# A change to a kernel

A Trainium2 kernel in raw Bass. Each change is traced through the code before it is run; then its result is given, and at the end why.

## The inputs

From the reference program:

~~~python
D_MODEL = 1024
BATCH = 1
SEQ = 512
DEPTH = 1
CHUNK = 64
LEFT_CHUNKS = 8
BAND = LEFT_CHUNKS + 1
EPS = 1e-5
D_FF = 2816
SSD_HEADS = 16
SSD_HEAD_DIM = 64
SSD_INNER = SSD_HEADS * SSD_HEAD_DIM
SSD_GROUPS = 2
SSD_STATE = 128
CONV_WIDTH = 4
CONV_DIM = SSD_INNER + 2 * SSD_GROUPS * SSD_STATE
ATT_HEADS = 8
ATT_HEAD_DIM = 64
ATT_INNER = ATT_HEADS * ATT_HEAD_DIM
MAX_REL = 256
MIX_WIDTH = SSD_INNER + ATT_INNER
PROJ_DIM = SSD_INNER + CONV_DIM + SSD_HEADS + 3 * ATT_INNER
DEPTH_2 = 2
PLE_DIM = 256
N_A_LAYERS = DEPTH_2 // 2
N_B_LAYERS = DEPTH_2 - N_A_LAYERS
GDN_HEADS = 8
GDN_HEAD_DIM = 128
GDN_WIDTH = GDN_HEADS * GDN_HEAD_DIM
GDN_CHUNK = 64
SB_HEADS = 8
SB_HEAD_DIM = 128
SB_WIDTH = SB_HEADS * SB_HEAD_DIM
SB_BLOCK = 128
FFN_HIDDEN = -(-8 * D_MODEL // (3 * 256)) * 256
EPS_2 = 1e-6
_drawn_inputs = setup_inputs
def setup_inputs(seed=0):
    out = dict(first_inputs(seed))
    for name, value in second_inputs(seed + 1).items():
        if name != "x":
            out[name + "_2"] = value
    return out
def setup_inputs(seed=0):
    import zlib
    import numpy as np
    out = dict(_drawn_inputs(seed))
    spreads = {}
    factors = {'ffn1_norm': 3.893,
     'ssd_norm': 3.308,
     'rel_bias': 8.0,
     'ffn2_norm': 6.852,
     'ln_mix_2': 3.123,
     'ln_ffn_2': 3.433,
     'ln_ple_2': 8.0,
     'gdn_norm_2': 5.903,
     'kv_norm_2': 5.655,
     'k_norm_2': 8.0,
     'sb_q_norm_2': 8.0}
    for name, (base, spread) in spreads.items():
        noise = np.random.default_rng([zlib.crc32(name.encode()), seed]).standard_normal(out[name].shape)
        drawn = base * np.exp(spread * noise) if base else spread * noise
        out[name] = __import__('jax').numpy.asarray(drawn.astype(out[name].dtype))
    for name, factor in factors.items():
        out[name] = (out[name] * factor).astype(out[name].dtype)
    return out
~~~

## The kernel

This version passes the check below. Parts that the changes do not touch are left out, as marked.

~~~python
from contextlib import ExitStack, contextmanager
import numpy as np
import concourse.bass as bass
from concourse import mybir
F32, F32R = mybir.dt.float32, mybir.dt.float32r
ALU, ACT, AX = mybir.AluOpType, mybir.ActivationFunctionType, mybir.AxisListType
P = 128
T = 512
NB = T // P
D = 1024
DK = D // P
D_FF = 2816
# ... lines 13 to 20 left out
W_SLOTS, RAW_SLOTS = 4, 2
# ... lines 22 to 25 left out
    plan, at = {}, 0
# ... lines 27 to 36 left out
MASKS = ["ident", "ones", "upper", "strict", "neg_tri", "neg_ones"] + [f"merge{b}" for b in LEVELS]
# ... lines 38 to 46 left out
        self.bank = 0
# ... lines 48 to 53 left out
        self.mids = 0
# ... lines 55 to 60 left out
        at = (self.unit, self.bank, self.group)
# ... lines 62 to 67 left out
        at = (self.unit, self.bank, self.group, self.prev_bank, self.squares)
# ... lines 69 to 74 left out
def each(eng, count, body, first=0, begin=0):
    at, end = begin + first, begin + count
# ... lines 77 to 96 left out
FILLS = ((("gate", 0), ("gate", 1), ("gate", 2)), (("gate", 3), ("gate", 4), ("out", 0, 0)),
         (("gate", 5), ("out", 1, 0), ("gate", 6)), (("gate", 7), ("out", 0, 1), ("out", 1, 1)))
AT_MIXER3 = AT_MIXER2 + 41 + FFN_UNITS + 10
SB_FILLS = ((("v", 0), ("v", 1)), (("v", 2), ("v", 3)), (("out", 0, 0), ("out", 1, 0)), (("out", 0, 1), ("out", 1, 1)))
# ... lines 101 to 117 left out
class Chain:
    def __init__(self, eng, sem):
        self.eng, self.sem, self.n, self.turn = eng, sem, 0, 0
    def step(self, ins):
        ins.then_inc(self.sem, 1)
        self.n += 1
    def wait(self):
        self.eng.wait_ge(self.sem, self.turn + self.n)
    def link(self, ins):
        self.step(ins)
        self.wait()
# ... lines 129 to 136 left out
def build(nc, units, x_t, p_t, vectors, constants, rel_table, out_t):
    base = (nc.sbuf_base + 31) // 32 * 32
    limit = nc.sbuf_usable_end
    KB = 1024
    def place(name, at, shape, dtype=F32):
        size = int(np.prod(shape[1:])) * 4
        assert base + at + size <= limit, (name, base + at + size, limit)
        return nc.alloc_sbuf_tensor_at(name, shape, dtype, offset=base + at)
    with ExitStack() as ctx:
        def sem(name):
            return ctx.enter_context(nc.semaphore(name))
# ... lines 148 to 153 left out
        mid_hi = place("mid_hi", 88 * KB, [P, 12, T], F32R)
        mid_lo = place("mid_lo", 112 * KB, [P, 12, T], F32R)
# ... lines 156 to 162 left out
        XG, MID_HI, MID_LO = 56 * KB, 88 * KB, 112 * KB
        M = 152 * KB
        mask = {name: const[:, i, :] for i, name in enumerate(MASKS)}
        ident, ones = mask["ident"], mask["ones"]
# ... lines 167 to 212 left out
        for n_, name in enumerate(("eg", "ao", "em", "at", "tt", "tm", "kb", "vb", "qkt", "kd")):
            gw[name] = [place(f"{name}{j}", MID_HI + (4 * n_ + 2 * j) * KB, [P, NB, P]) for j in range(2)]
        gw["dm"] = [place(f"dm{j}", MID_HI + (44 + 2 * j) * KB, [P, NB, P]) for j in range(2)]
        g_st = [place(f"g_st{j}", 138 * KB + j * 512, [P, P]) for j in range(2)]
        o_sq = [place(f"o_sq{j}", MID_HI + (40 + 2 * j) * KB, [P, T]) for j in range(2)]
        gate_at = (140 * KB, 142 * KB, M + 51 * KB + 256, M + 53 * KB + 256)
        gate2 = [place(f"gate2_{n_}", at, [P, T]) for n_, at in enumerate(gate_at)]
        k3 = place("k3", M, [P, 8, T])
        v3 = place("v3", M + 16 * KB, [P, NB, D])
# ... lines 222 to 227 stand in the diff
        ones_r = place("ones_r", M + 54 * KB, [P, P], F32R)
        n_rs3 = place("n_rs3", MID_LO + 16 * KB, [P, 4, T])
        ps = ctx.enter_context(nc.psum_tensor("ps", [P, 8, T], F32))
        s_const = sem("constants_loaded")
        s_const2 = sem("masks_loaded")
# ... lines 233 to 248 left out
        s_mhi = sem("mid_hi_ready")
        s_mlo = sem("mid_lo_ready")
# ... lines 251 to 273 left out
        def pe_column_layer(pe, w, count, after_first=None, x_hi=x_hi, x_lo=x_lo, sum_after=0):
            n0, b0, g = w.column_layer(count)
# ... lines 276 to 291 left out
        def pe_square_half(pe, w, tiles, rhs, ready):
            n0, b0, g, prev, _ = w.square_layer(tiles // 2)
# ... lines 294 to 312 left out
        def wait_square(eng, layer, units_, m):
            n0, _, _, _, squares = layer
# ... lines 315 to 318 left out
        def act_round(act, i, n):
# ... lines 320 to 322 left out
            nc.scalar.activation(w_hi[:, n % W_SLOTS, :], raw[:, n % RAW_SLOTS, :], ACT.Copy).then_inc(s_whi, 1)
        def act_ahead(act, n0, i, j):
            act_round(act, i, n0 + j + AHEAD)
        def act_prep(act, w, tiles, gain, ready, squares=True, x_hi=x_hi):
            c = COL[gain][0] if gain else None
            for m in tiles:
# ... lines 329 to 331 left out
                if gain:
                    nc.scalar.activation(x_hi[:, m, :], h[:, m, :], ACT.Copy, scale=vec[:, c + m:c + m + 1]).then_inc(s_xhi, 1)
# ... lines 334 to 339 left out
                if gain == "final_mix":
# ... lines 341 to 343 left out
                    nc.scalar.activation(sq2[:, m % 2, :], h[:, m, :], ACT.Square, scale=vec[:, f:f + 1]).then_inc(s_sq2, 1)
        def dve_prep(dve, w, tiles, gain, squares=True, x_hi=x_hi, x_lo=x_lo):
            for m in tiles:
                if gain:
                    c = COL[gain][0] + m
                    dve.wait_ge(s_xhi, w.tiles + 1)
                    nc.vector.scalar_tensor_tensor(out=x_lo[:, m, :], in0=h[:, m, :], scalar=vec[:, c:c + 1],
                                                   in1=x_hi[:, m, :].bitcast(F32), op0=ALU.mult, op1=ALU.subtract).then_inc(s_xlo, 1)
# ... lines 352 to 367 left out
        def act_rstd(act, w, bank, eps):
            act.wait_ge(s_msum, w.norms + 1)
            nc.scalar.activation(rstd[:, :], ps[:, bank, :], ACT.Ln, bias=eps, scale=1.0 / D).then_inc(s_lnv, 1)
            act.wait_ge(s_lnv, w.norms + 1)
            nc.scalar.activation(rstd[:, :], rstd[:, :], ACT.Exp, scale=-0.5).then_inc(s_rstd, 1)
            w.norms += 1
        def pe_ffn(pe, w, sum_after=0):
            for half, tiles in enumerate(HALVES):
# ... lines 376 to 382 left out
                for side in range(2):
                    pe_square_half(pe, w, tiles, lambda k: (mid_hi[:, k, :], mid_lo[:, k, :]),
                                   lambda k: pe.wait_ge(s_mlo, mids + k + 1))
                w.mids += tiles
        def act_ffn(act, w, eps, gain, load_p=None, early=0):
            for half, tiles in enumerate(HALVES):
# ... lines 389 to 397 left out
                def body(i, j):
                    if j >= ahead:
                        act_ahead(act, n0, i, j)
                    pair, done = j // 2 % 2, i * 2 + j // 2
                    if j % 2 == 0:
                        act.wait_ge(s_free, i * 4 + (b0 + j + 5))
                        nc.scalar.activation(ff_gate[:, pair, :], ff_gate[:, pair, :], ACT.Silu).then_inc(s_act1, 1)
                    else:
                        act.wait_ge(s_prod, gated + done + 1)
                        nc.scalar.activation(tile_at(mid_hi, done), ff_up[:, pair, :], ACT.Copy).then_inc(s_mhi, 1)
                each(act, 2 * tiles, body, first=max(1, ahead))
                if half == 1 and load_p is not None:
                    act.wait_ge(s_p, 16 * (w.plo // 2 + 1))
                    for k in range(2):
                        nc.scalar.activation(mid_hi[:, 10 + k, :], p_f[:, k, :], ACT.Copy).then_inc(s_phi, 1)
# ... lines 413 to 421 left out
        def dve_ffn(dve, w, scale, gain, split_p=False):
            for half, tiles in enumerate(HALVES):
# ... lines 424 to 428 left out
                def body(i, j):
                    u, pair, done = i * 4 + j, j // 2 % 2, i * 2 + j // 2
                    dve.wait_ge(s_used, n0 + u + 1)
                    if j % 2 == 0:
                        nc.vector.tensor_tensor(ff_gate[:, pair, :], ps[:, 4 * g + j % 4, :], rstd[:, :], ALU.mult).then_inc(s_free, 1)
# ... lines 434 to 450 left out
        def dve_add_to_h(dve, w, units_, side, scale, gain, prep=True):
# ... lines 452 to 509 left out
        OFF = {0: 4, 1: 8, 2: 7}
        def pairs():
            return [(0, 0), (0, 1), (0, 2), (0, 3), (1, 1), (1, 2), (1, 3), (3, 3), (2, 2), (2, 3)]
        PAIR = {p_: n_ for n_, p_ in enumerate(pairs())}
# ... lines 514 to 521 left out
        def pe_mixer1(pe, w):
# ... lines 523 to 541 left out
            def scores(x):
                rows, p = slice(64 * (x % 2), 64 * (x % 2) + 64), x // 2
                if x:
                    pe.wait_ge(s_sfree, x)
                for ib in range(NB):
                    last = nc.tensor.matmul(score_bank(ib), qk[rows, p, ib * P:(ib + 1) * P], qk[rows, 4 + p, 0:(ib + 1) * P], start=True, stop=True)
                last.then_inc(s_scores, 1)
# ... lines 549 to 558 left out
            def values(p):
                pe.wait_ge(s_pt, 6 * p + 6)
                if p == 0:
                    pe.wait_ge(s_free, b0 + 17)
                else:
                    pe.wait_ge(s_mlo, mids + p)
                for a in range(NB):
                    first = PAIR[a, a]
                    for j in range(2):
                        x = 2 * p + j
                        last = nc.tensor.matmul(ps[64 * j:64 * j + 64, OUT1, a * P:T], v_tok[:, a, 64 * x:64 * x + 64],
                                                at_pt[j][:, first:first + NB - a, :], start=(a == 0), stop=(a == NB - 1))
                last.then_inc(s_o, 1)
            def group_products(g_):
# ... lines 573 to 578 left out
                for m in range(NB):
                    b_block = bc[:, g_, m * P:(m + 1) * P]
                    last = nc.tensor.matmul(ps[:, 0, m * P:(m + 1) * P], b_block, bc[:, 2 + g_, m * P:(m + 1) * P], start=True, stop=True)
                    if m < NB - 1:
                        bk, at = divmod(OFF[m] * P, T)
# ... lines 584 to 640 left out
            def take(stream, count):
                for _ in range(count):
                    next(stream)
# ... lines 644 to 765 left out
        def act_mixer1(act, w, gain):
# ... lines 767 to 773 left out
            def exps(x):
                j = x % 2
                act.wait_ge(s_max, x + 1)
                for ib in range(NB):
                    last = nc.scalar.activation(score_row(j, ib), score_row(j, ib), ACT.Exp,
                                                bias=at_stat[:, j, 0, ib:ib + 1], accum_out=at_stat[:, j, 1, ib:ib + 1])
# ... lines 780 to 800 left out
            def conv_silu(c):
                act.wait_ge(s_conv, c + 1)
                _, dest = conv_tile1(c)
# ... lines 804 to 829 left out
            def decays(x):
# ... lines 831 to 834 left out
                for a in range(NB - 1):
                    for ib in range(a + 1, NB):
                        nc.scalar.activation(decay[:, slot, OFF[a] + ib - a - 1, :], ps[:, bank, ib * P:(ib + 1) * P], ACT.Exp,
                                             bias=bias_c[:, PAIR[a, ib], x:x + 1])
# ... lines 839 to 881 left out
        def dve_mixer1(dve, w, ch, gain):
# ... lines 883 to 896 left out
            def scale(x):
# ... lines 898 to 923 left out
            for m in range(NB):
                cols = slice(m * P, (m + 1) * P)
# ... lines 926 to 975 left out
            def weights(x):
                dve.wait_ge(s_dec, x + 1)
                nc.vector.tensor_tensor(decay[:, x % 4, :, :], decay[:, x % 4, :, :], cb[:, x // 8, :, :], ALU.mult).then_inc(s_m, 1)
# ... lines 979 to 1068 left out
        def pool_mixer1(pool, w, split_to):
            n0, _, _ = w.column_layer(9)
# ... lines 1071 to 1082 left out
        s_nq = sem("qk_normed")
# ... lines 1084 to 1139 left out
        def fill_tasks(p):
            tasks, end = [], 0
# ... lines 1142 to 1146 left out
        TASKS_BEFORE = [sum(len(fill_tasks(q)) for q in range(p)) for p in range(5)]
        PARTS_BEFORE = [3 * sum(item[0] == "out" for q in range(p) for item in FILLS[q]) for p in range(5)]
        def level(p, n, j):
            return (p * 6 + n) * 2 + j + 1
        def step(p, c, j):
            return p * 6 + 2 * c + j + 1
# ... lines 1153 to 1158 left out
        def level_out(j, part, b, c=None, side=None):
            at, n_ = part * 2 * P + (c * 64 if c is not None else 0), 64 if c is not None else 2 * P
            rows = slice(0, P) if side is None else slice(64 * side, 64 * side + 64)
            return ps[rows, LEVEL[j], at:at + n_].rearrange("p (g b) -> p g b", b=b)
        def pe_fill(pe, w, p):
            first = w.unit + 3 * p
            for t, (end, n, item, m) in enumerate(fill_tasks(p)):
                task, unit = TASKS_BEFORE[p] + t, first + n
# ... lines 1167 to 1211 left out
        def pe_mixer2(pe, w):
# ... lines 1213 to 1226 left out
            def products_of_k(p, j):
                x = 2 * p + j
                pe.wait_ge(s_gkb, x + 1)
                for c in range(NB):
                    cols = slice(c * P, (c + 1) * P)
                    last = nc.tensor.matmul(ps[:, SETUP[j], cols], qk2[:, 8 + x, cols], o_sq[j][:, cols], start=True, stop=True)
                last.then_inc(s_gkk, 1)
            def products_of_q(p, j):
                x = 2 * p + j
                pe.wait_ge(s_gin, x + 1)
                for c in range(NB):
                    cols = slice(c * P, (c + 1) * P)
# ... lines 1239 to 1286 left out
            def spare(stream, point):
                for _ in range(PIECES[point]):
                    next(stream)
            for p in range(4):
                stream = pe_fill(pe, w, p)
# ... lines 1292 to 1302 left out
                for n in range(6):
# ... lines 1304 to 1318 left out
                    for j in range(2):
                        x = 2 * p + j
                        if n == 1:
# ... lines 1322 to 1325 left out
                            for c in range(NB):
                                cols = slice(c * P, (c + 1) * P)
                                last = nc.tensor.transpose(ps[:, MOVED[j], cols], v2[:, x, cols], ident)
                            last.then_inc(s_gvt, 1)
                        if n == 2:
                            pe.wait_ge(s_gvb, x + 1)
                            for c in range(NB):
                                cols = slice(c * P, (c + 1) * P)
# ... lines 1334 to 1354 left out
                for j in range(2):
# ... lines 1356 to 1358 left out
                    for c in range(NB):
                        cols = slice(c * P, (c + 1) * P)
# ... lines 1361 to 1367 left out
                for c in range(NB):
                    cols = slice(c * P, (c + 1) * P)
# ... lines 1370 to 1409 left out
        def act_mixer2(act, w, gain):
# ... lines 1411 to 1433 left out
            def norms(b):
# ... lines 1435 to 1437 left out
                scale = (128.0, 128.0 * EPS_2) if b < 2 else (1.0, EPS_2)
# ... lines 1439 to 1479 left out
            first = w.unit
# ... lines 1481 to 1492 left out
            for p in range(4):
                for n in range(6):
# ... lines 1495 to 1513 left out
                    for j in range(2):
# ... lines 1515 to 1524 left out
                        if n == 2:
                            act.wait_ge(s_gcb, 1)
                            act.wait_ge(s_gkt, x + 1)
                            for c in range(NB):
                                cols = slice(c * P, (c + 1) * P)
# ... lines 1530 to 1573 left out
        def dve_mixer2(dve, w, ch, gain):
# ... lines 1575 to 1616 left out
                nc.vector.tensor_tensor(wide(gw["at"][j]), ps[:, SETUP[j], :], wide(gw["dm"][j]), ALU.mult).then_inc(s_gin, 1)
# ... lines 1618 to 1626 left out
            for u in range(N_QKV):
# ... lines 1628 to 1651 left out
                if u == 4:
# ... lines 1653 to 1655 left out
                    for m in range(NB):
                        cols = slice(m * P, (m + 1) * P)
# ... lines 1658 to 1677 left out
            dve.wait_ge(s_nq, 16)
            first, mids = w.unit, w.mids
            def take(p, taken, pieces):
                for t, (end, n, item, m) in enumerate(fill_tasks(p)):
                    if t < taken or end > pieces:
                        continue
                    task, unit = TASKS_BEFORE[p] + t, first + 3 * p + n
                    bank = SPARE[task % 2]
                    if item[0] == "gate":
                        x = item[1]
                        if x >= 4:
                            dve.wait_ge(s_on, x - 3)
                        dve.wait_ge(s_used, unit + 1)
                        nc.vector.tensor_tensor(gate2[x % 4][:, :], ps[:, bank, :], rstd[:, :], ALU.mult).then_inc(s_fill[task % 2], 1)
                        dve.wait_ge(s_fill[task % 2], task // 2 + 1)
                        dve.sem_inc(s_gev, 1)
                    else:
                        if m < 3:
                            parts = PARTS_BEFORE[p] + 3 * sum(other[0] == "out" for other in FILLS[p][:n])
                            dve.wait_ge(s_part, parts + m + 1)
                        else:
                            dve.wait_ge(s_used, unit + 1)
                        tile = 4 * item[1] + m
                        nc.vector.tensor_tensor(h[:, tile, :], ps[:, bank, :], h[:, tile, :], ALU.add).then_inc(s_fill[task % 2], 1)
                    taken = t + 1
                return taken
# ... lines 1704 to 1710 left out
            def out_lo(p, j):
                x = 2 * p + j
                dve.wait_ge(s_mhi, mids + x + 1)
                nc.vector.tensor_tensor(mid2_lo[:, x, :], v2[:, x, :], mid2_hi[:, x, :].bitcast(F32), ALU.subtract).then_inc(s_mlo, 1)
# ... lines 1715 to 1722 left out
            for p in range(4):
                taken = take(p, 0, pieces_to("b"))
                for n in range(6):
# ... lines 1726 to 1729 left out
                    for j in range(2):
# ... lines 1731 to 1734 left out
                        nc.vector.tensor_tensor(upper_half, upper_half, level_out(j, 1, b), ALU.subtract).then_inc(s_gd, 1)
# ... lines 1736 to 1751 left out
                    taken = take(p, taken, pieces_to(f"D{n}"))
# ... lines 1753 to 1758 left out
                for c in range(NB):
                    for j in range(2):
                        x = 2 * p + j
                        if c:
                            dve.wait_ge(s_guu, x + 1)
                            dve.wait_ge(s_gva, step(p, c - 1, j))
                            nc.vector.tensor_tensor(gw["vb"][j][:, c, :], gw["vb"][j][:, c, :], ps[:, LEVEL[j], 0:P], ALU.subtract).then_inc(s_gvn, 1)
                    for j in range(2):
                        x = 2 * p + j
                        if c < NB - 1:
                            dve.wait_ge(s_gop, step(p, c, j))
                            if c == 0:
                                nc.vector.tensor_copy(g_st[j][:, :], ps[:, LEVEL[j], P:2 * P]).then_inc(s_gs, 1)
                            else:
                                dve.wait_ge(s_gs, step(p, c - 1, j))
# ... lines 1774 to 1777 left out
                    taken = take(p, taken, pieces_to(f"s{c}" if c else "uw"))
# ... lines 1779 to 1798 left out
        def pool_mixer2(pool, w, split_to):
            w.column_layer(N_QKV)
            first = w.unit
            split_to(first + AHEAD)
            upper = mask["upper"].rearrange("p (a t) -> p a t", a=1).to_broadcast([P, NB, P])
            pool.wait_ge(s_nq, 16)
# ... lines 1805 to 1809 left out
            for p in range(4):
                for n in range(6):
# ... lines 1812 to 1824 left out
                    if n == 1:
                        split_to(first + AHEAD + 3 * p + 1)
                    if n == 5:
                        split_to(first + AHEAD + 3 * p + 2)
            split_to(first + AHEAD + 12)
# ... lines 1830 to 1833 left out
        def pe_embed(pe, w):
            for side in range(2):
                plo = w.plo
                pe_square_half(pe, w, 2, lambda k: (mid_hi[:, 10 + k, :], mid_lo[:, 10 + k, :]), lambda k: pe.wait_ge(s_plo, plo + k + 1))
# ... lines 1838 to 1841 left out
        def act_embed(act, w, gain):
            w.plo += 2
            for side in range(2):
                layer = w.square_layer(1)
                act_ahead(act, layer[0], 0, 0)
            n0, b0, g = w.column_layer(8)
            act_ahead(act, n0, 0, 0)
            act_rstd(act, w, 4 * (g ^ 1), EPS_2)
            for u in range(8):
                if u:
                    act_ahead(act, n0, 0, u)
                act.wait_ge(s_free, b0 + u + 5)
                nc.scalar.activation(ff_gate[:, u % 2, :], ff_gate[:, u % 2, :], ACT.Sigmoid).then_inc(s_gact, 1)
                if gain is not None:
                    if u:
                        act_prep(act, w, [u - 1], gain, lambda m: act.wait_ge(s_hup, w.hups + m + 1), x_hi=mid_hi)
            if gain is not None:
                act_prep(act, w, [7], gain, lambda m: act.wait_ge(s_hup, w.hups + m + 1), x_hi=mid_hi)
            w.hups += 8
        def dve_embed(dve, w, ch, gain):
# ... lines 1862 to 1870 left out
            for u in range(8):
# ... lines 1872 to 1874 left out
                ch.link(nc.vector.tensor_tensor(ff_gate[:, u % 2, :], ff_gate[:, u % 2, :], p_part[:, u, :], ALU.mult))
                nc.vector.tensor_tensor(h[:, u, :], h[:, u, :], ff_gate[:, u % 2, :], ALU.add).then_inc(s_hup, 1)
                if gain is not None and u:
                    dve_prep(dve, w, [u - 1], gain, x_hi=mid_hi, x_lo=mid_lo)
            if gain is not None:
                dve_prep(dve, w, [7], gain, x_hi=mid_hi, x_lo=mid_lo)
            w.hups += 8
# ... lines 1882 to 1887 stand in the diff
        s_swm = sem("sb_weights_masked")
        s_so = sem("sb_out")
        s_n32 = sem("qk_squares_in_full")
# ... lines 1891 to 1918 stand in the diff
            return t[:, j, :, :].rearrange("p a t -> p (a t)")
        def pe_mixer3(pe, w):
            n0, b0, g = w.column_layer(16)
            assert g == 0
            w.square_layer(4)
            def square_sum(c):
                pe.wait_ge(s_nsq, SUMS + c + 1)
# ... lines 1926 to 1933 left out
            for u in range(16):
                slot = (n0 + u) % W_SLOTS
                t_hi, t_lo = (mid_hi, mid_lo) if u < 8 else (x_hi, x_lo)
# ... lines 1937 to 1959 left out
            for kp in range(4):
# ... lines 1961 to 1963 left out
                for k2 in range(2):
                    k = 2 * kp + k2
                    hi, lo = w_hi[:, slot, k2 * T:(k2 + 1) * T], w_lo[:, slot, k2 * T:(k2 + 1) * T]
                    for m in range(NB):
                        if k == 0:
                            pe.wait_ge(s_free, b0 + 17 + m)
                        t_hi, t_lo = mid_hi[:, k, m * P:(m + 1) * P], mid_lo[:, k, m * P:(m + 1) * P]
                        out = ps[:, m, :]
                        nc.tensor.matmul(out, t_hi, hi, start=(k == 0), stop=False)
                        nc.tensor.matmul(out, t_lo, hi, start=False, stop=False)
                        last = nc.tensor.matmul(out, t_hi, lo, start=False, stop=(k == DK - 1))
                        if k == DK - 1 and m < 3:
                            last.then_inc(s_bank, 1)
                last.then_inc(s_used, 1)
# ... lines 1978 to 1985 stand in the diff
                    if item[0] == "v":
                        for k in range(DK):
                            unit = n0 + 20 + k // 2
                            slot, cols = unit % W_SLOTS, slice(k % 2 * T, (k % 2 + 1) * T)
                            pe.wait_ge(s_wlo, unit + 1)
                            t_hi, t_lo = mid_hi[:, k, m * P:(m + 1) * P], mid_lo[:, k, m * P:(m + 1) * P]
                            nc.tensor.matmul(out, t_hi, w_hi[:, slot, cols], start=(k == 0), stop=False)
                            nc.tensor.matmul(out, t_lo, w_hi[:, slot, cols], start=False, stop=False)
                            last = nc.tensor.matmul(out, t_hi, w_lo[:, slot, cols], start=False, stop=(k == DK - 1))
                            if m == 3 and k % 2 == 1:
                                last.then_inc(s_used, 1)
                            elif m < 3 and k == DK - 1:
                                last.then_inc(s_part, 1)
                            yield
                    else:
                        unit = n0 + 24 + 2 * item[2] + item[1]
                        slot = unit % W_SLOTS
                        pe.wait_ge(s_wlo, unit + 1)
                        for k2 in range(2):
                            x, at = 2 * item[2] + k2, k2 * T + m * P
                            pe.wait_ge(s_mlo, mids + x + 1)
                            hi, lo = w_hi[:, slot, at:at + P], w_lo[:, slot, at:at + P]
                            nc.tensor.matmul(out, hi, mid_hi[:, sb_tile(x), :], start=(k2 == 0), stop=False)
                            nc.tensor.matmul(out, hi, mid_lo[:, sb_tile(x), :], start=False, stop=False)
                            last = nc.tensor.matmul(out, lo, mid_hi[:, sb_tile(x), :], start=False, stop=(k2 == 1))
# ... lines 2011 to 2064 stand in the diff
            w.square_layer(2)
            def out_unit(unit, side, kp, final):
                slot = unit % W_SLOTS
                pe.wait_ge(s_wlo, unit + 1)
                for m, bank in enumerate(SIDES3[side]):
                    if not final and side == 0 and m >= 2:
                        pe.wait_ge(s_mlo, mids + 5 + m)
                    if not final and side == 1 and m >= 2:
                        pe.wait_ge(s_fill[m - 2], TASKS_BEFORE[4] // 2 + 10)
                    for k2 in range(2):
                        x, at = 2 * kp + k2, k2 * T + m * P
                        if m == 0:
                            pe.wait_ge(s_mlo, mids + x + 1)
                        hi, lo = w_hi[:, slot, at:at + P], w_lo[:, slot, at:at + P]
                        out = ps[:, bank, :]
                        nc.tensor.matmul(out, hi, mid_hi[:, sb_tile(x), :], start=(not final and k2 == 0), stop=False)
                        nc.tensor.matmul(out, hi, mid_lo[:, sb_tile(x), :], start=False, stop=False)
                        last = nc.tensor.matmul(out, lo, mid_hi[:, sb_tile(x), :], start=False, stop=(final and k2 == 1))
# ... lines 2083 to 2090 left out
        def act_mixer3(act, w, gain):
            n0, b0, g = w.column_layer(16)
            w.square_layer(4)
            act_ahead(act, n0, 0, 0)
            act_rstd(act, w, 4, EPS_2)
            def square(c):
                act.wait_ge(s_n32, c + 2)
                if c >= 4:
                    act.wait_ge(s_nsum, SUMS + c - 3)
                nc.scalar.activation(n_hi3[:, c % 4, :], n_sq3[:, c % 3, :], ACT.Copy).then_inc(s_nhi, 1)
            def norms(b):
                act.wait_ge(s_nsum, SUMS + 4 * b + 4)
                if b:
                    act.wait_ge(s_nq, SUMS + 4 * b)
                scale = (1.0 / P, EPS_2) if b < 2 else (1.0, P * EPS_2)
                nc.scalar.activation(n_rs3[:, :, :], ps[:, 4:8, :], ACT.Ln, bias=scale[1], scale=scale[0]).then_inc(s_nln, 1)
                act.wait_ge(s_nln, BATCHES + b + 1)
                nc.scalar.activation(n_rs3[:, :, :], n_rs3[:, :, :], ACT.Exp, scale=-0.5).then_inc(s_nrs, 1)
            for u in range(16):
                if u in (6, 10, 14):
                    norms(u // 4 - 1)
                if u:
                    act_ahead(act, n0, 0, u)
                    square(u - 1)
                if u < 4:
                    act_prep(act, w, range(2 * u, 2 * u + 2), "ln_mix1", lambda m: None, squares=False)
            for kp in range(4):
                act_ahead(act, n0, 0, 16 + kp)
                if kp == 0:
                    square(15)
# ... lines 2121 to 2152 stand in the diff
            layers = [w.square_layer(2), w.square_layer(2)]
            act_round(act, 0, n_t + 1 + AHEAD)
            w.mids += 8
            for side in range(2):
                act_round(act, 0, n_t + 2 + side + AHEAD)
                act_prep(act, w, range(4 * side, 4 * side + 4), gain, lambda m: act.wait_ge(s_free, layers[side][1] + m % 4 + 5))
        def dve_mixer3(dve, w, ch, gain):
# ... lines 2160 to 2162 left out
            def normed(b):
                dve.wait_ge(s_nrs, BATCHES + b + 1)
                src, name = (k3, "k_norm") if b < 2 else (q3, "sb_q_norm")
                for t in range(4):
                    m = 4 * (b % 2) + t
                    nc.vector.scalar_tensor_tensor(out=src[:, m, :], in0=src[:, m, :], scalar=vec[:, COL[name][0]:COL[name][0] + 1],
                                                   in1=n_rs3[:, t, :], op0=ALU.mult, op1=ALU.mult).then_inc(s_nq, 1)
            nc.vector.tensor_copy(ones_r[:, :], ones).then_inc(s_n32, 1)
            def square_lo(c):
                dve.wait_ge(s_nhi, c + 1)
                nc.vector.tensor_tensor(n_lo3[:, c % 3, :], n_sq3[:, c % 3, :], n_hi3[:, c % 4, :].bitcast(F32), ALU.subtract).then_inc(s_nsq, 1)
            for u in range(16):
                dest = k3[:, u, :] if u < 8 else q3[:, u - 8, :]
                dve.wait_ge(s_used, n0 + u + 1)
                nc.vector.tensor_tensor(dest, ps[:, u % 4, :], rstd[:, :], ALU.mult).then_inc(s_free, 1)
                if u >= 3:
                    dve.wait_ge(s_nsum, SUMS + u - 2)
# ... lines 2180 to 2187 left out
                    nc.vector.tensor_copy(rcol[:, :], ps[:, 7, 0:NB]).then_inc(s_rcol, 1)
                if u in (7, 11, 15):
                    normed(u // 4 - 1)
            square_lo(15)
            layer = w.square_layer(4)
            dve.wait_ge(s_rcol, 2)
# ... lines 2194 to 2204 stand in the diff
                        dve.wait_ge(s_part, part)
                    elif item[0] == "v":
                        dve.wait_ge(s_used, n0 + 24)
                    else:
                        dve.wait_ge(s_used, n0 + 25 + 2 * item[2] + item[1])
                    if item[0] == "v":
                        nc.vector.tensor_scalar(v3[:, m, T:2 * T], ps[:, SPARE[d], :], rcol[:, m:m + 1], None, ALU.mult).then_inc(s_fill[d], 1)
# ... lines 2212 to 2241 stand in the diff
            for side in range(2):
                layer = w.square_layer(2)
                for m in range(4):
                    if m < 3:
                        dve.wait_ge(s_bank, 3 * layer[4] + m + 1)
                    else:
# ... lines 2248 to 2255 left out
        def _(sp):
            def load(i, n, at=None):
                at = n if at is None else at
# ... lines 2259 to 2262 left out
            for part in range(4):
                rows = slice(2 * part * P, 2 * (part + 1) * P)
                sp.dma_start(h[:, 2 * part:2 * part + 2, :], x_t[rows, :].rearrange("(k p) t -> p k t", p=P)).then_inc(s_x[part], 16)
                if part == 1:
# ... lines 2267 to 2286 left out
            for part in range(4):
                sp.wait_ge(s_hup, 16 + 2 * (part + 1))
                rows = slice(2 * part * P, 2 * (part + 1) * P)
                sp.dma_start(out_t[rows, :].rearrange("(k p) t -> p k t", p=P), h[:, 2 * part:2 * part + 2, :]).then_inc(s_out, 16)
            sp.wait_ge(s_out, 64)
        @block.gpsimd
        def _(pool):
            w = Walk()
            pool_at = [0]
            def split_to(end):
                n0 = pool_at[0]
                def body(i, j):
                    n = n0 + j
                    pool.wait_ge(s_whi, i * 4 + (n + 1))
                    nc.gpsimd.tensor_tensor(w_lo[:, n % W_SLOTS, :], raw[:, n % RAW_SLOTS, :], w_hi[:, n % W_SLOTS, :].bitcast(F32), ALU.subtract).then_inc(s_wlo, 1)
# ... lines 2302 to 2315 left out
        def _(pe):
# ... lines 2317 to 2331 left out
        def _(act):
# ... lines 2333 to 2350 left out
        def _(dve):
# ... lines 2352 to 2372 left out
def kernel(**inputs):
# ... lines 2374 to 2385 left out
    def ffn_units(gate, up, down):
        parts, at = [], 0
        for tiles in HALVES:
            cols = slice(at * P, (at + tiles) * P)
# ... lines 2390 to 2415 left out
        at, n = COL[name]
# ... lines 2417 to 2444 left out
~~~

## The check

Each version is built for the chip and then run in the instruction-level simulator with its race detector on. The run must end, and the outputs must be finite and agree with the reference within bounds. A version can fail by a data race, a semaphore race, a deadlock, NaN or inf, wrong values, a read of memory that it has not written, or a refusal by the build. The simulator fills memory that was never written with NaN and refuses most reads of bytes that still belong to an earlier tile.

## Change 1, to the kernel above

~~~diff
--- before.py
+++ after.py
@@ -222,6 +222,9 @@
         q3 = place("q3", M + 32 * KB, [P, 8, T])
         sb_l = place("sb_l", XG, [P, 2, 10, P])
         sb_sp = place("sb_sp", XG + 10 * KB, [P, 2, 10, P])
+        sb_lo = place("sb_lo", XG + 10 * KB, [P, 2, 10, P], F32R)
+        sb_hi = place("sb_hi", XG + 20 * KB, [P, 2, 10, P], F32R)
+        tri_r = place("tri_r", XG + 30 * KB, [P, 2, P], F32R)
         n_hi3 = place("n_hi3", MID_HI + 16 * KB, [P, 4, T], F32R)
         n_sq3 = place("n_sq3", M + 48 * KB, [P, 3, T])
         n_lo3 = place("n_lo3", M + 48 * KB, [P, 3, T], F32R)
@@ -1882,6 +1885,10 @@
         s_sz = sem("sb_scores")
         s_ssp = sem("sb_softplus")
         s_sln = sem("sb_steps")
+        s_tri = sem("sb_masks_rounded")
+        s_soff = sem("sb_off_weights")
+        s_shi = sem("sb_softplus_hi")
+        s_slo = sem("sb_softplus_lo")
         s_slw = sem("sb_log_weights")
         s_sw = sem("sb_weights")
         s_swc = sem("sb_diagonal_clamped")
@@ -1891,28 +1898,24 @@
         s_nhi = sem("qk_squares_hi")
         SUMS, BATCHES = 16, 4
         SIDES3 = ((1, 2, 0, 3), (4, 5, 6, 7))
-        MAIN3, LATE3 = 12, 14
+        FIRST3 = (6, 5)
+        STEP3 = [(4, 2, 1)] * 6 + [(4, 3, 0), (4, 0, 0)]
+        assert sum(FIRST3) + sum(map(sum, STEP3)) == 64
         def sb_tile(x):
             return 8 + x if x < 4 else x - 4
-        def sb_fill(p):
-            first = TASKS_BEFORE[4] + (2 * p if p < 2 else 4 + 8 * (p - 2))
-            parts = PARTS_BEFORE[4] + (2 * p if p < 2 else 3 + 6 * (p - 2))
-            tasks = []
-            for item in SB_FILLS[p]:
-                if item[0] == "v":
-                    tasks.append((8 * len(tasks) + 8, item, item[1], first + len(tasks), parts + len(tasks) + 1))
-                else:
-                    for m in range(4):
-                        tasks.append((2 * len(tasks) + 2, item, m, first + len(tasks), parts + 3 * item[1] + m + 1))
+        def sb_tasks():
+            tasks, end, parts = [], 0, 0
+            for pair in SB_FILLS:
+                for item in pair:
+                    for m in (item[1],) if item[0] == "v" else range(4):
+                        end += 8 if item[0] == "v" else 2
+                        parts += m < 3
+                        tasks.append((end, item, m, TASKS_BEFORE[4] + len(tasks), PARTS_BEFORE[4] + parts))
             return tasks
-        def sb_pairs():
-            terms = [("neg_tri", 0, 0, NB), ("neg_tri", NB, NB, NB), ("neg_tri", 2 * NB, 2 * NB, 2)]
-            for a in range(NB):
-                for c in range(a + 1, NB):
-                    terms.append(("neg_ones", c, OFF[a] + c - a - 1, 1))
-                    if c < NB - 1:
-                        terms.append(("neg_ones", OFF[c], OFF[a] + c - a, NB - 1 - c))
-            return terms
+        def pieces3(x, part):
+            return sum(FIRST3) + sum(map(sum, STEP3[:x])) + sum(STEP3[x][:part + 1])
+        ROW3 = (0, 4, 8, 7)
+        SUFFIXES = ((0, 0, 0, 4), (0, 4, 4, 4), (0, 8, 8, 2), (1, 4, 1, 3), (1, 8, 2, 2), (1, 7, 3, 1), (1, 8, 5, 2), (1, 7, 6, 1), (1, 7, 9, 1))
         def sb_z(j):
             return ps[:, 3 * j:3 * j + 3, :].rearrange("p a t -> p (a t)")
         def sb_flat(t, j):
@@ -1978,8 +1981,8 @@
                 if kp < 2:
                     square_sum(14 + kp)
             mids = w.mids
-            def fill(p):
-                for end, item, m, task, part in sb_fill(p):
+            def fill():
+                for end, item, m, task, part in sb_tasks():
                     d = task % 2
                     out = ps[:, SPARE[d], :]
                     pe.wait_ge(s_fill[d], task // 2)
@@ -2011,54 +2014,53 @@
                             if k2 == 1:
                                 last.then_inc(s_used if m == 3 else s_part, 1)
                             yield
-            def scores(p, j):
-                x, b = 2 * p + j, 3 * j
-                pe.wait_ge(s_nq, SUMS + (12 if p < 2 else 16))
-                if p:
+            def scores(x):
+                b = 3 * (x % 2)
+                pe.wait_ge(s_nq, SUMS + (12 if x < 4 else 16))
+                if x >= 2:
                     pe.wait_ge(s_mlo, mids + x - 1)
-                for a in range(NB - 1):
-                    bk, at = divmod(b * T + OFF[a] * P, T)
-                    nc.tensor.matmul(ps[:, bk, at:at + (NB - 1 - a) * P], k3[:, x, a * P:(a + 1) * P], q3[:, x, (a + 1) * P:T],
-                                     start=(a != 2), stop=False, skip_group_check=True)
+                for a in (0, 1, 3, 2):
+                    bk, at = divmod(b * T + ROW3[a] * P, T)
+                    last = nc.tensor.matmul(ps[:, bk, at:at + (NB - a) * P], k3[:, x, a * P:(a + 1) * P], q3[:, x, a * P:T],
+                                            start=(a != 3), stop=False, skip_group_check=True)
+                last.then_inc(s_sz, 1)
+            def suffixes(x):
+                j = x % 2
+                for ready, part in ((s_shi, sb_hi), (s_slo, sb_lo)):
+                    pe.wait_ge(ready, x + 1)
+                    for kind, src, dst, n_ in SUFFIXES:
+                        bk, at = divmod(3 * j * T + dst * P, T)
+                        last = nc.tensor.matmul(ps[:, bk, at:at + n_ * P], tri_r[:, kind, :], part[:, j, src:src + n_, :],
+                                                start=False, stop=True, skip_group_check=True)
+                last.then_inc(s_slw, 1)
+            def values(x):
+                j, b = x % 2, 3 * (x % 2)
+                cols = slice(x * P, (x + 1) * P)
+                pe.wait_ge(s_soff, x + 1)
+                pe.wait_ge(s_swm, x + 1)
                 for a in range(NB):
-                    cols = slice(a * P, (a + 1) * P)
-                    last = nc.tensor.matmul(ps[:, b, cols], k3[:, x, cols], q3[:, x, cols], start=(a == 0), stop=False, skip_group_check=True)
-                last.then_inc(s_sz, 1)
-            def suffixes(p, j):
-                pe.wait_ge(s_ssp, 2 * p + j + 1)
-                for name, src, dst, n_ in sb_pairs():
-                    bk, at = divmod(3 * j * T + dst * P, T)
-                    last = nc.tensor.matmul(ps[:, bk, at:at + n_ * P], mask[name], sb_sp[:, j, src:src + n_, :],
-                                            start=False, stop=True, skip_group_check=True)
-                last.then_inc(s_slw, 1)
-            def values(p, j):
-                x, b = 2 * p + j, 3 * j
-                cols = slice(x * P, (x + 1) * P)
-                pe.wait_ge(s_swm, x + 1)
-                for a in range(NB - 1):
-                    nc.tensor.matmul(ps[:, b, a * P:(a + 1) * P], v3[:, a, cols], sb_l[:, j, a, :],
-                                     start=(a == 0), stop=False, skip_group_check=True)
-                    nc.tensor.matmul(ps[:, b, (a + 1) * P:T], v3[:, a, cols], sb_l[:, j, OFF[a]:OFF[a] + NB - 1 - a, :],
-                                     start=False, stop=False, skip_group_check=True)
-                nc.tensor.matmul(ps[:, b, (NB - 1) * P:T], v3[:, NB - 1, cols], sb_l[:, j, NB - 1, :],
-                                 start=False, stop=True, skip_group_check=True).then_inc(s_so, 1)
+                    last = nc.tensor.matmul(ps[:, b, a * P:T], v3[:, a, cols], sb_l[:, j, ROW3[a]:ROW3[a] + NB - a, :],
+                                            start=(a == 0), stop=(a == NB - 1), skip_group_check=True)
+                last.then_inc(s_so, 1)
+            pe.wait_ge(s_tri, 2)
             pe.wait_ge(s_free, b0 + 24)
             pe.wait_ge(s_nln, BATCHES + 4)
-            for p in range(4):
-                stream = fill(p)
-                for j in range(2):
-                    scores(p, j)
-                for _ in range(MAIN3):
+            stream = fill()
+            def spare(count):
+                for _ in range(count):
                     next(stream)
-                for j in range(2):
-                    suffixes(p, j)
-                for _ in range(LATE3 - MAIN3):
-                    next(stream)
-                values(p, 0)
-                for _ in range(16 - LATE3):
-                    next(stream)
-                values(p, 1)
-                assert next(stream, None) is None
+            for x in range(2):
+                scores(x)
+                spare(FIRST3[x])
+            for x in range(8):
+                suffixes(x)
+                spare(STEP3[x][0])
+                values(x)
+                spare(STEP3[x][1])
+                if x < 6:
+                    scores(x + 2)
+                spare(STEP3[x][2])
+            assert next(stream, None) is None
             w.unit += 8
             n_t = w.unit
             w.square_layer(2)
@@ -2121,32 +2123,47 @@
                 if kp == 2:
                     norms(3)
             ch = w.act_steps
-            for p in range(4):
-                if p == 0:
-                    act_ahead(act, n0, 0, 20)
-                for j in range(2):
-                    x, l_ = 2 * p + j, sb_flat(sb_l, j)
-                    act.wait_ge(s_sz, x + 1)
-                    if p:
-                        act.wait_ge(s_so, x - 1)
-                    ch.link(nc.scalar.activation(l_, sb_z(j)[:, 0:10 * P], ACT.Abs))
-                    ch.step(nc.scalar.activation(l_, l_, ACT.Exp, scale=-1.0))
+            def gap(x):
+                j = x % 2
+                l_ = sb_flat(sb_l, j)
+                act.wait_ge(s_sz, x + 1)
+                if x >= 2:
+                    act.wait_ge(s_so, x - 1)
+                ch.link(nc.scalar.activation(l_, sb_z(j)[:, 0:10 * P], ACT.Abs))
+                ch.step(nc.scalar.activation(l_, l_, ACT.Exp, scale=-1.0))
+            def log_part(x):
                 ch.wait()
-                for j in range(2):
-                    nc.scalar.activation(sb_flat(sb_l, j), sb_flat(sb_l, j), ACT.Ln, bias=1.0).then_inc(s_sln, 1)
-                for n in ((), (21, 22), (25,), (27,))[p]:
-                    act_ahead(act, n0, 0, n)
-                for j in range(2):
-                    x, l_ = 2 * p + j, sb_flat(sb_l, j)
-                    act.wait_ge(s_slw, x + 1)
-                    nc.scalar.activation(l_[:, 4 * P:10 * P], sb_z(j)[:, 4 * P:10 * P], ACT.Exp)
-                    act.wait_ge(s_swc, x + 1)
-                    nc.scalar.activation(l_[:, 0:4 * P], l_[:, 0:4 * P], ACT.Exp).then_inc(s_sw, 1)
-                for j in range(2):
-                    x = 2 * p + j
-                    act.wait_ge(s_so, x + 1)
-                    nc.scalar.activation(mid_hi[:, sb_tile(x), :], ps[:, 3 * j, :], ACT.Copy).then_inc(s_mhi, 1)
-                for n in ((), (23, 24), (26,), (28,))[p]:
+                nc.scalar.activation(sb_flat(sb_l, x % 2), sb_flat(sb_l, x % 2), ACT.Ln, bias=1.0).then_inc(s_sln, 1)
+            def softplus_hi(x):
+                act.wait_ge(s_ssp, x + 1)
+                nc.scalar.activation(sb_flat(sb_hi, x % 2), sb_flat(sb_sp, x % 2), ACT.Copy).then_inc(s_shi, 1)
+            def weights(x):
+                j = x % 2
+                l_ = sb_flat(sb_l, j)
+                act.wait_ge(s_swc, x + 1)
+                nc.scalar.activation(sb_l[:, j, 0:9:4, :], sb_l[:, j, 0:9:4, :], ACT.Exp)
+                nc.scalar.activation(sb_l[:, j, 7, :], sb_l[:, j, 7, :], ACT.Exp).then_inc(s_sw, 1)
+                for a in range(NB - 1):
+                    off = slice((ROW3[a] + 1) * P, (ROW3[a] + NB - a) * P)
+                    last = nc.scalar.activation(l_[:, off], sb_z(j)[:, off], ACT.Exp)
+                last.then_inc(s_soff, 1)
+            act_ahead(act, n0, 0, 20)
+            gap(0)
+            log_part(0)
+            softplus_hi(0)
+            for x in range(8):
+                if x < 7:
+                    gap(x + 1)
+                weights(x)
+                if x == 2:
+                    act_ahead(act, n0, 0, 21)
+                if x < 7:
+                    log_part(x + 1)
+                act.wait_ge(s_so, x + 1)
+                nc.scalar.activation(mid_hi[:, sb_tile(x), :], ps[:, 3 * (x % 2), :], ACT.Copy).then_inc(s_mhi, 1)
+                if x < 7:
+                    softplus_hi(x + 1)
+                for n in {2: (22,), 3: (23, 24), 4: (25,), 5: (26,), 6: (27,), 7: (28,)}.get(x, ()):
                     act_ahead(act, n0, 0, n)
             w.unit += 8
             n_t = w.unit
@@ -2194,11 +2211,13 @@
             for m in range(NB):
                 wait_square(dve, (n0 + 16,) + layer[1:], 4, m)
                 nc.vector.tensor_scalar(v3[:, m, 0:T], ps[:, m, :], rcol[:, m:m + 1], None, ALU.mult).then_inc(s_free, 1)
-            strict = mask["strict"].rearrange("p (a t) -> p a t", a=1).to_broadcast([P, NB, P])
+            strict = mask["strict"].rearrange("p (a t) -> p a t", a=1).to_broadcast([P, 3, P])
+            nc.vector.tensor_copy(tri_r[:, 0, :], mask["neg_tri"]).then_inc(s_tri, 1)
+            nc.vector.tensor_copy(tri_r[:, 1, :], mask["neg_ones"]).then_inc(s_tri, 1)
             mids = w.mids
-            def take(p, begin, end):
-                for at, item, m, task, part in sb_fill(p):
-                    if at <= begin or at > end:
+            def take(taken, end):
+                for at, item, m, task, part in sb_tasks():
+                    if at <= taken or at > end:
                         continue
                     d = task % 2
                     if m < 3:
@@ -2212,30 +2231,40 @@
                     else:
                         tile = 4 * item[1] + m
                         nc.vector.tensor_tensor(h[:, tile, :], ps[:, SPARE[d], :], h[:, tile, :], ALU.add).then_inc(s_fill[d], 1)
-            def softplus(p, j):
-                dve.wait_ge(s_sln, 2 * p + j + 1)
+                return end
+            def softplus(x):
+                j = x % 2
+                dve.wait_ge(s_sln, x + 1)
                 ch.link(nc.vector.scalar_tensor_tensor(out=sb_flat(sb_sp, j), in0=sb_z(j)[:, 0:10 * P], scalar=0.0,
                                                        in1=sb_flat(sb_l, j), op0=ALU.max, op1=ALU.add))
-                nc.vector.tensor_tensor(sb_sp[:, j, 0:NB, :], sb_sp[:, j, 0:NB, :], strict, ALU.mult).then_inc(s_ssp, 1)
-            for p in range(4):
-                early = 0 if p < 2 else 8
-                take(p, 0, early)
-                softplus(p, 0)
-                take(p, early, MAIN3)
-                softplus(p, 1)
-                if p == 0:
-                    normed(3)
-                for j in range(2):
-                    x = 2 * p + j
-                    dve.wait_ge(s_slw, x + 1)
-                    nc.vector.tensor_scalar(sb_flat(sb_l, j)[:, 0:4 * P], ps[:, 3 * j, :], 0.0, None, ALU.min).then_inc(s_swc, 1)
-                    dve.wait_ge(s_sw, x + 1)
-                    nc.vector.tensor_tensor(sb_l[:, j, 0:NB, :], sb_l[:, j, 0:NB, :], strict, ALU.mult).then_inc(s_swm, 1)
-                take(p, MAIN3, 16)
-                for j in range(2):
-                    x = 2 * p + j
-                    dve.wait_ge(s_mhi, mids + x + 1)
-                    nc.vector.tensor_tensor(mid_lo[:, sb_tile(x), :], ps[:, 3 * j, :], mid_hi[:, sb_tile(x), :].bitcast(F32), ALU.subtract).then_inc(s_mlo, 1)
+                nc.vector.tensor_tensor(sb_sp[:, j, 0:9:4, :], sb_sp[:, j, 0:9:4, :], strict, ALU.mult)
+                nc.vector.tensor_tensor(sb_sp[:, j, 7, :], sb_sp[:, j, 7, :], mask["strict"], ALU.mult).then_inc(s_ssp, 1)
+            def softplus_lo(x):
+                j = x % 2
+                dve.wait_ge(s_shi, x + 1)
+                nc.vector.tensor_tensor(sb_flat(sb_lo, j), sb_flat(sb_sp, j), sb_flat(sb_hi, j).bitcast(F32), ALU.subtract).then_inc(s_slo, 1)
+            normed(3)
+            softplus(0)
+            softplus_lo(0)
+            taken = take(0, sum(FIRST3))
+            for x in range(8):
+                j, begin = x % 2, pieces3(x, 0) - STEP3[x][0]
+                dve.wait_ge(s_slw, x + 1)
+                nc.vector.tensor_scalar(sb_l[:, j, 0:9:4, :], ps[:, 3 * j:3 * j + 3, 0:P], 0.0, None, ALU.min)
+                nc.vector.tensor_scalar(sb_l[:, j, 7, :], ps[:, 3 * j + 1, 3 * P:T], 0.0, None, ALU.min).then_inc(s_swc, 1)
+                taken = take(taken, begin + 2)
+                dve.wait_ge(s_sw, x + 1)
+                nc.vector.tensor_tensor(sb_l[:, j, 0:9:4, :], sb_l[:, j, 0:9:4, :], strict, ALU.mult)
+                nc.vector.tensor_tensor(sb_l[:, j, 7, :], sb_l[:, j, 7, :], mask["strict"], ALU.mult).then_inc(s_swm, 1)
+                taken = take(taken, pieces3(x, 0))
+                if x < 7:
+                    softplus(x + 1)
+                dve.wait_ge(s_mhi, mids + x + 1)
+                nc.vector.tensor_tensor(mid_lo[:, sb_tile(x), :], ps[:, 3 * j, :], mid_hi[:, sb_tile(x), :].bitcast(F32), ALU.subtract).then_inc(s_mlo, 1)
+                taken = take(taken, pieces3(x, 1))
+                if x < 7:
+                    softplus_lo(x + 1)
+                taken = take(taken, pieces3(x, 2))
             w.unit += 8
             w.mids += 8
             n_t = w.unit
~~~

### Trace

1. Hunks in order.
- Placement: `sb_lo` (10 KB at XG+10 KB, the bytes of `sb_sp`), `sb_hi` (10 KB at XG+20 KB), `tri_r` (1 KB at XG+30 KB), all F32R.
- Semaphores: new `s_tri`, `s_soff`, `s_shi`, `s_slo`.
- Tables: `sb_tasks`, `pieces3`, `FIRST3`, `STEP3`, `ROW3`, `SUFFIXES` replace `sb_fill`, `sb_pairs`, `MAIN3`, `LATE3`.
- PE: one `fill()` stream; per-head `scores`, `suffixes` (F32R, hi then lo), `values`; banks 3j..3j+2.
- ACT: `gap`, `log_part`, `softplus_hi`, `weights`, and moved `act_ahead` calls.
- DVE: `tri_r` copies, `softplus`, `softplus_lo`, strided clamps and masks, rescheduled `take`; `normed(3)` moves first.

2. Space. The new tensors end at 56+31 = 87 KB, below MID_HI at 88 KB. `x_hi`/`x_lo` are used as operands up to u = 15. Could `tri_r` overwrite something PE still reads? DVE passes `dve.wait_ge(s_used, n0 + u + 1)` with u = 15 before the copies, so those matmuls are complete. `sb_hi` is written later still, behind `s_ssp`. The next layer's `act_prep` comes after `s_free` of the output units, which PE issues after `suffixes(7)`.

3. Layout. Rows start at blocks 0, 4, 8, 7 with 4, 3, 2, 1 blocks: row 0 in bank 0, row 1 plus row 3 in bank 1, row 2 in bank 2. `for a in (0, 1, 3, 2)` with `start=(a != 3)`: row 1 clears bank 1, then row 3 writes block 7 with its bits clear. The Trainium skill's PSUM page says such a matmul overwrites where the bit is clear and adds where it is set. Row 3 therefore overwrites, and later suffix matmuls add. No matmul crosses a bank: `(0, 4, 4, 4)` stays in blocks 4 to 7.

4. Do the nine suffix terms match the old pairs? Triangle terms cover blocks 0-3, 4-7 and 8-9. For key 0: row 1 (4,5,6) to 1,2,3; row 2 (8,9) to 2,3; row 3 (7) to 3. For key 1: 8,9 to 5,6 and 7 to 6. For key 2: 7 to 9. That is every later key block for each query block. The masked diagonals 0, 4, 8, 7 come from `0:9:4` and index 7. The clamp reads columns 0:P of three banks (blocks 0, 4, 8) and `3 * P:T` of bank 1 (block 7). Off exponents cover 1-3, 5-6 and 9. All ten blocks are covered once.

5. Operands. `tri_r` is written as F32R by `tensor_copy`; `sb_hi` by an ACT Copy; `sb_lo` by a DVE subtract. Each is produced under its F32R name before PE reads it: `pe.wait_ge(s_tri, 2)`, `pe.wait_ge(ready, x + 1)`. Both matmul operands are F32R. Softplus has one PSUM input. Hi plus lo keeps most of the precision of the fp32 softplus, and -1 and 0 are exact.

6. Can the alias `sb_lo`/`sb_sp` race? ACT reads `sb_sp` after `s_ssp`; DVE overwrites after `dve.wait_ge(s_shi, x + 1)`, elementwise at the same addresses. The next writer of that slot is `softplus(x+2)`, run at iteration x+1 after `s_slw` ≥ x+2, hence after `suffixes(x)`. `softplus_hi(x+2)` follows `s_so` ≥ x+2, which also follows `suffixes(x)`. Closed.

7. `sb_l[j]`. `gap(x)` waits `s_so` ≥ x-1, the end of `values(x-2)`. Abs is linked before Exp, and `ch.wait()` precedes Ln, even with `weights(x-1)` between. The clamp is behind `s_slw`; the diagonal exponent is behind `s_swc`; the mask is behind `s_sw`. The first exponent and first clamp carry no increment; is that enough? The skill's PSUM page states ScalarE and VectorE queues are strict FIFO, so the increment on the later one covers both. `values` waits on `s_soff` and `s_swm`.

8. PSUM readers. `values(x)` overwrites bank 3j only after the off exponents (`s_soff`) and the clamp (before `s_swm`). `scores(x+2)` waits `s_mlo` ≥ mids+x+1, the last reader of that bank; banks 3j+1 and 3j+2 were already released by `values(x)`. DVE's `softplus(x+1)` touches the other head's banks while ACT reads head x. ACT starts no read of bank j during DVE's clamp, since it waits `s_swc`. The initial banks are guarded by `s_free` b0+24 and `s_nln`.

9. Fill pacing. Totals: 11 + 6·7 + 7 + 4 = 64, matching 4·8 + 16·2. Take x = 0: pieces 12-15 precede `values(0)`, and DVE takes up to 13, then 15, on the same side; 16-17 follow `values(0)`; 18 follows `scores(2)`. Piece 17 begins task 2 and needs task 0 emptied, done by `take(0, 11)`.
Middle, x = 4: begin is 39. PE needs pieces 40-43 before `values(4)`; piece 43 starts task 9 and needs task 7 (end 40) emptied. Could that deadlock with DVE waiting on `s_sw`? `take(taken, begin + 2)` empties to 41 before `dve.wait_ge(s_sw, x + 1)`.
At x = 6, begin 53: piece 57 needs task 14 (end 54), and the take reaches 55. At x = 7, pieces 61-64 need tasks 16 and 17 (ends 58, 60), emptied by the x = 6 take to 60. Twenty tasks give ten fills per bank, agreeing with `TASKS_BEFORE[4] // 2 + 10`. The part counts accumulate one per m < 3, as PE increments them.

10. Weight rounds. The definition of AHEAD is left out; the old schedule needed units 20-23 after only call 20, so it is at least 3, and four slots suggest 3. Call 21 rounds unit 24 and needs unit 20 released at piece 26; PE does 26-29 before `values(2)`, without needing ACT at that point. Call 22 needs piece 28. Calls 23 and 24 at x = 3 need pieces 30 and 32, both done in step 2. Calls 25-28 need 40, 48, 56, 64, reached in steps 4, 5, 6, 7 before `values`. In the other direction, unit 24 is wanted at piece 33 (step 3) and rounded at x = 2; unit 25 at piece 41, rounded at x = 2; units 26 and 27 at pieces 49 and 57, rounded at x = 3. No cycle.

11. Tile reuse. `sb_tile(4)` is `mid_hi[0]`, and the v fill reads `mid_hi` until piece 32. That piece ends step 2, ahead of `values(4)`, and the ACT copy waits `s_so`. `mid_lo[8]` overlies `n_rs3`; `normed(3)` is issued earlier on DVE, the `ch.link` wait in `softplus(0)` covers its reads, and its results feed `s_nq` 16 for `scores(4)`. The last of the v3 columns for heads 4-7 are emptied at the x = 2 takes, before `s_swm` 5 on the same queue. Out fills at pieces 33 and 49 need `s_mlo` for heads 0-3, finished by step 3.

12. The first head cannot cycle: `scores(0)`, `gap(0)`, Ln, `normed(3)` and `softplus(0)`, `softplus_hi(0)`, `softplus_lo(0)`, `suffixes(0)`. At x = 1, `gap(2)` needs `scores(2)`, which needs `s_mlo` for head 0; DVE gives this before `softplus_lo(1)`, and ACT's `softplus_hi(1)` precedes `gap(2)`. The final output waits on `s_mlo` 7 and 8 match banks 0 and 3.

13. Nothing found fails. The riskiest access is the in-place `sb_lo` write over `sb_sp`, closed by `dve.wait_ge(s_shi, x + 1)`; the riskiest wait is the fill at x = 4 and x = 6, closed by the take to `begin + 2`. Remaining doubt lies in omitted lines and builder limits on the strided slices. The forecast is a pass.

Verdict before the run: it passes the check (chance of passing: 86 in 100).

### Result

The version passed the check. It also gave the right result on a Trainium2 chip.

## Why change 1 passed

A near version failed with a data race:

~~~text
PsumBankConflict: PSUM bank conflict (core 0): Activation READ(ps) and the earlier DVE READ(ps) both use PSUM bank 0, partitions 0-31, and nothing orders them: the earlier instruction is DVE instruction #1283 and engine Activation is only synchronized with DVE instructions through #1281.
Prior Instruction I-16682 : DVE TensorScalarPtr wait:S[sb_log_weights]>=1 out=[dt.float32@sb_l_142_set:[[2560, 128], [512, 3], [1, 128]]] in=[dt.float32@ps_set:[[4096, 128], [512, 3], [1, 128]], 0] op0=AluOpType.min reverse0=False op1=AluOpType.bypass reverse1=False apply_transpose=False is_tensor_scalar_addr=False is_scalar_tensor_tensor=False is_tensor_tensor_scan=False negate_second_output=False 
[cut]
~~~

From that version to this one:

~~~diff
--- before.py
+++ after.py
@@ -2141,12 +2141,11 @@
                 j = x % 2
                 l_ = sb_flat(sb_l, j)
-                act.wait_ge(s_slw, x + 1)
+                act.wait_ge(s_swc, x + 1)
+                nc.scalar.activation(sb_l[:, j, 0:9:4, :], sb_l[:, j, 0:9:4, :], ACT.Exp)
+                nc.scalar.activation(sb_l[:, j, 7, :], sb_l[:, j, 7, :], ACT.Exp).then_inc(s_sw, 1)
                 for a in range(NB - 1):
                     off = slice((ROW3[a] + 1) * P, (ROW3[a] + NB - a) * P)
                     last = nc.scalar.activation(l_[:, off], sb_z(j)[:, off], ACT.Exp)
                 last.then_inc(s_soff, 1)
-                act.wait_ge(s_swc, x + 1)
-                nc.scalar.activation(sb_l[:, j, 0:9:4, :], sb_l[:, j, 0:9:4, :], ACT.Exp)
-                nc.scalar.activation(sb_l[:, j, 7, :], sb_l[:, j, 7, :], ACT.Exp).then_inc(s_sw, 1)
             act_ahead(act, n0, 0, 20)
             gap(0)
@@ -2245,4 +2244,5 @@
                 dve.wait_ge(s_shi, x + 1)
                 nc.vector.tensor_tensor(sb_flat(sb_lo, j), sb_flat(sb_sp, j), sb_flat(sb_hi, j).bitcast(F32), ALU.subtract).then_inc(s_slo, 1)
+            normed(3)
             softplus(0)
             softplus_lo(0)
@@ -2265,6 +2265,4 @@
                 if x < 7:
                     softplus_lo(x + 1)
-                if x == 0:
-                    normed(3)
                 taken = take(taken, pieces3(x, 2))
             w.unit += 8
~~~

The tightest place is the pair of reads of head x's score banks after the suffix matmuls. DVE's clamps read blocks 0, 4, 8 and 7; ACT's off-diagonal `Exp` reads `sb_z(j)[:, off]`, blocks 1 to 3, 5 to 6 and 9, which lie in the same three banks. The columns are disjoint, but the Trainium skill's PSUM page counts a collision per bank and quadrant, reads against reads included.

`act.wait_ge(s_swc, x + 1)` at the head of `weights` keeps them apart. Its increment is on the second clamp, and the VectorE queue is strict FIFO, so both clamps are covered before ACT reads.

The near version waited `s_slw` there, the same semaphore that releases the clamp, and only waited `s_swc` after the off-diagonal reads. Its message shows that: Activation READ of bank 0 against DVE `TensorScalarPtr`, `op0=AluOpType.min`, `wait:S[sb_log_weights]>=1`, with ACT synchronized only through DVE instruction #1281, not #1283. The ACT instruction is not printed; likely it is the first off-diagonal `Exp` of head 0. The rule comes from the skill page and the message alike.

The diff also moves `normed(3)` ahead of the loop, which the message does not report. In the near version the x = 0 write of `mid_lo[:, sb_tile(0), :]`, tile 8, would land on `n_rs3` before `normed(3)` read it; step 11 checks that order.

The trace in hindsight. The forecast was right. Step 8 decided it: "ACT starts no read of bank j during DVE's clamp, since it waits `s_swc`" is the order that the near version lacked. The recount agrees: 11 + 42 + 7 + 4 = 64 pieces, begins of 39, 53 and 60 at x = 4, 6 and 7, and ten blocks each covered once. Step 10 rested on a guess at AHEAD, step 2 on an unprinted place for `x_hi`, and step 8 on how far the `s_free` and `s_nln` waits cover the initial banks; the pass settles these for this schedule, and so do the doubts about builder limits on strided slices. Step 13 named the `sb_lo` alias as the riskiest, though the near failure lay at step 8's wait.

To carry over. When a PSUM read by one engine is split so that two engines read different columns, check by bank and quadrant that one engine waits for the other's completion, not merely that both wait for the same producer.
